# A change to a kernel

A Trainium2 kernel in Tile. Each change is traced through the code before it is run; then its result is given, and at the end why.

## The inputs

From the reference program:

~~~python
D_MODEL = 1024
BATCH = 1
SEQ = 512
DEPTH = 2
HEAD_DIM = 64
N_HEADS_A = D_MODEL // (2 * HEAD_DIM)
N_HEADS_B = D_MODEL // (2 * HEAD_DIM)
N_KV_B = N_HEADS_B // 4
N_HEADS_C = D_MODEL // HEAD_DIM
WINDOW_B = 128
DILATION_PAIRS = ((128, 1), (512, 4), (2048, 16))
BLOCK = 128
D_FF = 4 * D_MODEL
EPS = 1e-6
EVEN_IN_WIDTH = 3 * N_HEADS_A * HEAD_DIM + N_HEADS_B * HEAD_DIM + 2 * N_KV_B * HEAD_DIM
EVEN_MIX_WIDTH = (N_HEADS_A + N_HEADS_B) * HEAD_DIM
ODD_IN_WIDTH = 3 * N_HEADS_C * HEAD_DIM + N_HEADS_C
ODD_MIX_WIDTH = N_HEADS_C * HEAD_DIM
kernel_name = "hybrid_dilated_swa_sink_fox_sqrelu"
_drawn_inputs = setup_inputs
def setup_inputs(seed: int = 0) -> dict:
    key = jax.random.key(seed)
    ks = jax.random.split(key, 18)
    n_even = (DEPTH + 1) // 2
    n_odd = DEPTH // 2
    d = D_MODEL
    def nrm(k, shape, fan_in):
        return jax.random.normal(k, shape, jnp.float32) * fan_in ** -0.5
    def gain(k, shape):
        return 1.0 + 0.02 * jax.random.normal(k, shape, jnp.float32)
    return {
        "x": jax.random.normal(ks[0], (BATCH, SEQ, d), jnp.float32),
        "g_mix": gain(ks[1], (DEPTH, d)),
        "g_mlp": gain(ks[2], (DEPTH, d)),
        "w_in_even": nrm(ks[3], (n_even, d, EVEN_IN_WIDTH), d),
        "a_q_gain": gain(ks[4], (n_even, HEAD_DIM)),
        "a_k_gain": gain(ks[5], (n_even, HEAD_DIM)),
        "b_q_gain": gain(ks[6], (n_even, HEAD_DIM)),
        "b_k_gain": gain(ks[7], (n_even, HEAD_DIM)),
        "b_sinks": 0.5 * jax.random.normal(ks[8], (n_even, N_HEADS_B), jnp.float32),
        "w_out_even": nrm(ks[9], (n_even, EVEN_MIX_WIDTH, d), EVEN_MIX_WIDTH),
        "w_in_odd": nrm(ks[10], (n_odd, d, ODD_IN_WIDTH), d),
        "b_forget": jax.random.uniform(ks[11], (n_odd, N_HEADS_C), jnp.float32, 2.0, 6.0),
        "c_q_gain": gain(ks[12], (n_odd, HEAD_DIM)),
        "c_k_gain": gain(ks[13], (n_odd, HEAD_DIM)),
        "w_out_odd": nrm(ks[14], (n_odd, ODD_MIX_WIDTH, d), ODD_MIX_WIDTH),
        "w_up": nrm(ks[15], (DEPTH, d, D_FF), d),
        "w_down": nrm(ks[16], (DEPTH, D_FF, d), D_FF),
    }
def setup_inputs(seed=0):
    import zlib
    import numpy as np
    out = dict(_drawn_inputs(seed))
    spreads = {}
    factors = {'g_mix': 4.632,
     'a_q_gain': 8.0,
     'a_k_gain': 8.0,
     'b_q_gain': 8.0,
     'b_k_gain': 8.0,
     'c_q_gain': 8.0,
     'c_k_gain': 8.0,
     'b_sinks': 64.0}
    for name, (base, spread) in spreads.items():
        noise = np.random.default_rng([zlib.crc32(name.encode()), seed]).standard_normal(out[name].shape)
        drawn = base * np.exp(spread * noise) if base else spread * noise
        out[name] = __import__('jax').numpy.asarray(drawn.astype(out[name].dtype))
    for name, factor in factors.items():
        out[name] = (out[name] * factor).astype(out[name].dtype)
    return out
~~~

## The kernel

This version passes the check below. Parts that the changes do not touch are left out, as marked.

~~~python
from contextlib import ExitStack
import numpy as np
import concourse.bass as bass
import concourse.tile as tile
from concourse import mybir
from concourse.masks import make_identity
F32 = mybir.dt.float32
F32R = mybir.dt.float32r
BF16 = mybir.dt.bfloat16
I32 = mybir.dt.int32
AF = mybir.ActivationFunctionType
OP = mybir.AluOpType
AX = mybir.AxisListType
PSUM = bass.MemoryType.PSUM
P = 128
S = 512
D = 1024
DC = D // P
NT = S // P
FF = 4096
HD = 64
EPS = 1e-6
# ... lines 23 to 33 stand in the diff
def trunk(ctx, tc, x, g_mix, g_mlp, w_in_even, a_q_gain, a_k_gain, b_q_gain, b_k_gain, b_sinks,
          w_out_even, w_in_odd, b_forget, c_q_gain, c_k_gain, w_out_odd, w_up, w_down, out):
    nc = tc.nc
    slopes = (2.0 ** (-8.0 * np.arange(1, 17) / 16)).astype(np.float32)
    consts = ctx.enter_context(tc.tile_pool(name="consts", bufs=1))
    small = ctx.enter_context(tc.tile_pool(name="small", bufs=2))
    act = ctx.enter_context(tc.tile_pool(name="act", bufs=14))
    wp = ctx.enter_context(tc.tile_pool(name="wp", bufs=3))
    ps = ctx.enter_context(tc.tile_pool(name="ps", bufs=1, space=PSUM))
    dram = ctx.enter_context(tc.tile_pool(name="dram", bufs=1, space=bass.MemoryType.DRAM))
    def bank(tag, name):
        return ps.tile([P, 512], F32, tag=tag, bufs=BANKS[tag], name=name)
    def slot(name):
        return act.tile([P, 2, 512], F32R, tag="act", name=name)
    def acc_slot(name):
        return act.tile([P, 2, 512], F32, tag="acc", bufs=4, name=name)
    ident = consts.tile([P, P], F32, name="ident")
    make_identity(nc, ident)
    identb = consts.tile([P, P], BF16, name="identb")
    nc.vector.tensor_copy(identb, ident)
    ones = consts.tile([P, P], F32, name="ones")
    nc.vector.memset(ones, 1.0)
    warm = consts.tile([P, 1], F32, name="warm")
    nc.scalar.activation(warm, ones[:, :1], AF.Exp)
    gcol = consts.tile([P, 40], F32, name="gcol")
    gg = consts.tile([P, 3], F32, name="gg")
    nsink = consts.tile([P, HA], F32, name="nsink")
    bfor = consts.tile([P, HC], F32, name="bfor")
    maskb = consts.tile([P, P], BF16, name="maskb")
    nc.gpsimd.memset(maskb, 0.0)
    nc.gpsimd.affine_select(out=maskb, in_=maskb, pattern=[[-1, P]], compare_op=OP.is_ge, fill=-BIG,
                            base=0, channel_multiplier=1)
    xsp = dram.tile([DC // 2, P, 2, 512], F32, name="xsp")
# ... lines 67 to 73 stand in the diff
                 .rearrange("p (t h) -> p t h", h=n) for i in range(2))
        b = small.tile([P, NT * 8], I32, tag="rsqb", name="rsqb")[:, :NT * n].rearrange("p (t h) -> p t h", h=n)
        nc.vector.tensor_scalar(b, v.bitcast(I32), 1, None, op0=OP.logical_shift_right)
        nc.vector.tensor_scalar(y.bitcast(I32), b, -1.0, float(0x5f3759df), op0=OP.mult, op1=OP.add)
        for k in range(3):
            nc.vector.scalar_tensor_tensor(t1, v, -0.5, y, op0=OP.mult, op1=OP.mult)
            nc.vector.tensor_mul(t1, t1, y)
            nc.vector.scalar_tensor_tensor(dst if k == 2 else y, t1, 1.5, y, op0=OP.add, op1=OP.mult)
    def col_stats(ms):
        v = small.tile([P, NT], F32, tag="msv", name="msv")
        nc.vector.tensor_scalar(v, ms, 1.0 / D, EPS, op0=OP.mult, op1=OP.add)
        nc.vector.tensor_scalar_mul(ecol, v, EPS)
        rsqrt_small(rcol.unsqueeze(2), v.unsqueeze(2))
    def split(dst_h, dst_l, src, eng, lo="dve"):
        if eng == "act":
            nc.scalar.copy(dst_h, src)
        elif eng == "pool":
            nc.gpsimd.tensor_scalar(dst_h, src, 1.0, 1.0, op0=OP.mult, op1=OP.mult)
        else:
            nc.vector.tensor_copy(dst_h, src)
        (nc.gpsimd if lo == "pool" else nc.vector).tensor_sub(dst_l, src, dst_h.bitcast(F32))
# ... lines 95 to 116 stand in the diff
            if li == 0:
                dist = ap.tile([P, 512], mybir.dt.float16, tag="dist", name="dist")
# ... lines 119 to 129 stand in the diff
                kw = 4 if n == 256 else 2
                w = 1024 // kw if n <= 512 and n in (256, 512) else n
                for k0 in range(0, DC, kw):
                    srcs, o = [], 0
# ... lines 134 to 140 stand in the diff
                            kk = k - k0
# ... lines 142 to 150 stand in the diff
            def norm_heads(outs, nh):
                w = nh * HD
                qk = [ap.tile([P, 2, 512], F32, tag="qk", bufs=2, name="qk") for _ in range(2)]
                ss = small.tile([P, NT, 8], F32, tag="ss", name="ss")
                for t in range(NT):
                    q = qk[t // 2][:, t % 2, :w]
                    nc.scalar.copy(q, outs[t][:, :w])
                    sq = ap.tile([P, 512], F32, tag="sq", bufs=2, name="sq")
                    nc.scalar.activation(sq[:, :w], outs[t][:, :w], AF.Square)
                    nc.vector.reduce_sum(ss[:, t, :nh], sq[:, :w].rearrange("p (h d) -> p h d", d=HD), axis=AX.X)
                v = small.tile([P, NT, 8], F32, tag="ssv", name="ssv")
                for t in range(NT):
                    nc.vector.tensor_scalar(v[:, t, :nh], ss[:, t, :nh], 1.0 / HD, ecol[:, t:t + 1],
                                            op0=OP.mult, op1=OP.add)
                rs = small.tile([P, NT, 8], F32, tag="rs", name="rs")
                rsqrt_small(rs[:, :, :nh], v[:, :, :nh])
                for t in range(NT):
                    q = qk[t // 2][:, t % 2, :w].rearrange("p (h d) -> p h d", d=HD)
                    eng = nc.gpsimd if t % 2 else nc.vector
                    eng.tensor_mul(q, q, rs[:, t, :nh].unsqueeze(2).to_broadcast([P, nh, HD]))
                return qk
            def head_T(qk, off):
                pt = bank("pT", "qkT")
                for t in range(NT):
                    nc.tensor.transpose(pt[:, t * P:(t + 1) * P], qk[t // 2][:, t % 2, off:off + P], ident)
                return pt
            def prep_q(qk, off):
                pt = head_T(qk, off)
                q = ap.tile([P, 2, 512], F32R, tag="Q", bufs=2, name="Q")
                for h in range(2):
                    r = slice(h * HD, (h + 1) * HD)
                    r2 = slice((1 - h) * HD, (2 - h) * HD)
                    nc.scalar.copy(q[r, h], pt[r])
                    nc.vector.tensor_sub(q[r2, h], pt[r], q[r, h].bitcast(F32))
                return q
            def prep_k(qk, off, g):
# ... lines 187 to 193 stand in the diff
                    nc.sync.dma_start(k[r2].bitcast(F32), k[r].bitcast(F32))
                    ks.append(k)
                return ks
            def prep_v(outs, off, nh, i):
                V = vset[i % 2]
                for t in range(NT):
                    src = outs[t][:, off:off + nh * HD].rearrange("p (h d) -> p h d", d=HD)
                    scale_split(V[:, t, :nh, :HD], V[:, t, :nh, HD:], src, rcol[:, t:t + 1])
                return V
            def scores(q, k, j, kind, h, pr):
                bias = ap.tile([P, 512], F32, tag="bias", bufs=2, name="bias")
                if kind == "a":
                    nc.vector.scalar_tensor_tensor(bias, dist, -8.0 * float(slopes[HA + h]), lt, op0=OP.mult, op1=OP.add)
                elif kind == "b":
                    nc.vector.scalar_tensor_tensor(bias[:, :256], dist[:, 256:], -8.0 * float(slopes[h]), lb,
                                                   op0=OP.mult, op1=OP.add)
                else:
                    nc.sync.dma_start(bias, csp[h:h + 1, :].to_broadcast([P, S]))
                negm = small.tile([P, NT], F32, tag="negm", name="negm")
                den = small.tile([P, NT], F32, tag="den", name="den")
                rden = small.tile([P, NT], F32, tag="rden", name="rden")
                for i in range(NT):
                    qs = q[:, j, i * P:(i + 1) * P]
                    s = bank("pT", "S")
                    if kind == "b":
                        k0 = max(i - 1, 0) * P
                        n, nv = 256, (P if i == 0 else 256)
                    else:
                        k0 = 0
                        nv = (i + 1) * P
                        n = max(nv, 256)
                    nc.tensor.matmul(s[:, :n], qs, k[:, 0, k0:k0 + n], start=True, stop=False)
                    nc.tensor.matmul(s[:, :n], qs, k[:, 1, k0:k0 + n], start=False, stop=kind != "c")
# ... lines 227 to 229 left out
                    elif kind == "a":
# ... lines 231 to 233 left out
                    p = ap.tile([P, (i + 1) * P + (4 if i < 2 else 0)], F32, tag=f"P{i}", bufs=2, name="P")
# ... lines 235 to 238 left out
                    nc.vector.tensor_tensor_reduce(
                        out=p[:, :nv], in0=s[:, :nv], in1=b, op0=OP.add, op1=OP.min, scale=-0.125,
                        scalar=nsink[:, h:h + 1] if kind == "b" else 3e38, accum_out=negm[:, i:i + 1])
                    nc.scalar.activation(p[:, :ne], p[:, :ne], AF.Exp, scale=-1.0, bias=negm[:, i:i + 1],
                                         accum_out=den[:, i:i + 1])
                    pr.append(p)
                    nc.vector.reciprocal(rden[:, i:i + 1], den[:, i:i + 1])
                    nc.gpsimd.tensor_scalar(p[:, :nv], p[:, :nv], rden[:, i:i + 1], 1.0, op0=OP.mult, op1=OP.mult)
# ... lines 247 to 254 stand in the diff
                    n = len(blocks) * P
                    for i in blocks:
                        kb = c - (max(i - 1, 0) if kind == "b" else 0)
# ... lines 258 to 264 stand in the diff
                        dst, rhs = p3[:, :, :256], p3[:, :, :256]
                        cols = slice(256, 512)
                    else:
                        dst, rhs = p3[:, :, 384:512], p3[:, :, 256:512]
                        cols = slice(256, 512)
                    nc.scalar.copy(dst[:, 0], pt[:, :n])
                    nc.vector.tensor_sub(dst[:, 1], pt[:, :n], dst[:, 0].bitcast(F32))
                    pts.append((rhs, cols))
                    yield
                po = bank("pT", "O")
                for n_, c in enumerate((0, 2, 1, 3) if kind == "b" else (0, 1, 2, 3)):
                    rhs, cols = pts[c]
                    for part in range(2):
                        nc.tensor.matmul(po[:, cols], V[:, c, vs], rhs[:, part], start=n_ == 0 and part == 0,
                                         stop=n_ == 3 and part == 1, skip_group_check=True)
                r = slice(j * HD, (j + 1) * HD)
                nc.scalar.copy(yf[r], po[HD:])
                nc.vector.tensor_add(yf[r], po[:HD], yf[r])
                yield
            ys = [None] * 8
            def head_values(prev):
                if prev is None:
                    return
                pr, kind, V, vs, yf, j, n = prev
                yield from values(pr, kind, V, vs, yf, j)
# ... lines 290 to 294 left out
            def attend(get, koff, V, vslot, kind, h0, np_, y0):
                for p_ in range(np_):
                    q, kk = get(p_)
                    yf = ap.tile([P, 512], F32, tag="yf", bufs=1, name="yf")
                    yield
                    for j in range(2):
                        h = h0 + 2 * p_ + j
                        pr = []
                        old = head_values(last_head[0])
                        for i, _ in enumerate(scores(q, kk[j], j, kind, h, pr)):
                            yield
                            if i >= LAGS["abc".index(kind)] and next(old, 0) is None:
                                yield
                        for _ in old:
                            yield
                        last_head[0] = (pr, kind, V(), vslot(2 * p_ + j), yf, j, y0 + p_)
            def last_values():
                for _ in head_values(last_head[0]):
                    yield
                last_head[0] = None
            def chain(*gens):
                for g in gens:
                    yield from g
            def run(att, n_att, dense, n_dense, lead=0.0):
                a = d = 0
                while True:
                    if d / n_dense <= (a + lead * n_att) / n_att or att is None:
                        if next(dense, "end") == "end":
                            break
                        d += 1
                    else:
                        if next(att, "end") == "end":
                            att = None
                        a += 1
# ... lines 329 to 363 stand in the diff
                    st["v", g] = prep_v(outs, 0, 4, i)
                return use
            def qk_use(key, nh):
                def use(outs):
                    st["qk", key] = norm_heads(outs, nh)
                return use
            def all_of(gen):
                for _ in gen:
                    pass
            if li == 0:
# ... lines 374 to 377 left out
                def att_a(g):
                    def get(p_):
                        qk = st["qk", g]
                        return prep_q(qk, p_ * P), prep_k(qk, 256 + p_ * P, gg[:, 0:1])
                    return attend(get, 256, lambda: st["v", g], lambda j: j, "a", 4 * g, 2, 2 * g)
# ... lines 383 to 387 left out
                def att_b():
                    def get(p_):
                        if p_ == 0:
                            st["kb"] = prep_k(st["k", "b"], 0, gg[:, 1:2])
                        k = st["kb"][p_ // 2]
                        return prep_q(st["qk", "b"], p_ * P), [k, k]
                    return attend(get, 0, lambda: st["v", 3], lambda j: j // 4, "b", 0, 4, 4)
                first, qk0 = start(ap, hT), qk_a(0)
                for half in range(2):
                    next(first)
                    for _ in range(4 + 2 * half):
                        next(qk0)
                next(first)
                all_of(qk0)
                make_tables(ap, dist, lt, lb)
# ... lines 403 to 411 stand in the diff
                def v_c(g):
                    return project([(2048 + g * 256, 2048 + g * 256 + 256)], v_use(g, g))
                def vf_c():
                    def use(outs):
                        forget(ap, outs)
                        v_use(0, 0)(outs)
                    return project([(2048, 2304), (3072, 3088)], use)
                def att_c(g):
                    def get(p_):
                        qk = st["qk", g]
                        return prep_q(qk, p_ * P), prep_k(qk, 256 + p_ * P, gg[:, 2:3])
                    return attend(get, 256, lambda: st["v", g], lambda j: j, "c", 4 * g, 2, 2 * g)
                all_of(vf_c())
# ... lines 425 to 444 stand in the diff
            for i in range(2):
                nc.sync.dma_start(xt[2 * half + i], x[0, i * 256:(i + 1) * 256, half * 512:(half + 1) * 512]
                                  .rearrange("(t p) d -> p t d", p=P))
        def gains(rows, n, o):
            pg = bank("pA", "pg")
            nc.tensor.transpose(pg[:, :n], rows[:n, :], ident[:n, :n])
            nc.vector.tensor_copy(gcol[:, o:o + n], pg[:, :n])
        def chunk(c):
            pt = bank("pT", "xT")
            for t in range(NT):
                nc.tensor.transpose(pt[:, t * P:(t + 1) * P],
                                    xt[c // 4 * 2 + t // 2][:, t % 2, (c % 4) * P:(c % 4 + 1) * P], ident)
            h = slot(f"h0_{c}")
            scale_split(h[:, 0], h[:, 1], pt, gcol[:, c:c + 1])
            hT.append(h)
            if c % 2 == 0:
                xs.append(ap.tile([P, 2, 512], F32, tag="qk", bufs=2, name="xs"))
            nc.scalar.copy(xs[-1][:, c % 2], pt)
            if c % 2:
                nc.gpsimd.dma_start(xsp[c // 2], xs[-1])
        xs = []
        rows = ap.tile([P, P], F32, tag="P0", bufs=2, name="rows")
        nc.sync.dma_start(rows[:16], g_mix.rearrange("l (c p) -> (l c) p", p=P))
        load_x(0)
        gains(rows, 16, 0)
# ... lines 470 to 476 left out
        rows = ap.tile([P, P], F32, tag="P0", bufs=2, name="rows")
# ... lines 478 to 488 left out
                junk = ap.tile([P, 512], F32, tag="sq", bufs=2, name="junk")
# ... lines 490 to 496 left out
    def make_tables(ap, dist, lt, lb):
# ... lines 498 to 502 left out
        f = ap.tile([P, 512], F32, tag="sq", bufs=2, name="f")
# ... lines 504 to 510 left out
        nc.vector.tensor_scalar(f, lt, 0.0, -8.0 * BIG, op0=OP.is_equal, op1=OP.mult)
        for n in (2, 3):
            nc.vector.tensor_scalar(mf, lt, float(n), float(8 * np.log(n)), op0=OP.is_equal, op1=OP.mult)
            nc.vector.tensor_add(f, f, mf)
        nc.vector.tensor_copy(lt, f)
        nc.vector.tensor_scalar(f[:, :256], dist[:, 256:], 0.0, -8.0 * BIG, op0=OP.is_lt, op1=OP.mult)
        nc.vector.tensor_scalar(lb, dist[:, 256:], 128.0, -8.0 * BIG, op0=OP.is_ge, op1=OP.mult)
        nc.vector.tensor_add(lb, lb, f[:, :256])
    def forget(ap, outs):
        z = ap.tile([P, NT, HC], F32, tag="fz", name="fz")
        for t in range(NT):
            nc.vector.scalar_tensor_tensor(z[:, t], outs[t][:, 256:256 + HC], rcol[:, t:t + 1], bfor,
                                           op0=OP.mult, op1=OP.add)
        pz = bank("pT", "pz")
        for t in range(NT):
            nc.tensor.transpose(pz[:HC, t * P:(t + 1) * P], z[:, t], ident)
        e = ap.tile([HC, S], F32, tag="bias", bufs=2, name="fe")
        nc.scalar.activation(e, pz[:HC], AF.Abs)
        nc.scalar.activation(e, e, AF.Exp, scale=-1.0)
        nc.scalar.activation(e, e, AF.Ln, bias=1.0)
        lf = ap.tile([HC, S], F32, tag="bias", bufs=2, name="lf")
        nc.vector.scalar_tensor_tensor(lf, pz[:HC], 0.0, e, op0=OP.min, op1=OP.subtract)
        nc.vector.tensor_scalar_mul(lf, lf, -8.0)
        one = ap.tile([HC, S], F32, tag="sq", bufs=2, name="one")
        nc.vector.memset(one, 1.0)
# ... lines 536 to 620 stand in the diff
    import concourse.bacc as bacc
    from concourse.bass_utils import run_bass_kernel_spmd
    nc = bacc.Bacc("TRN2", target_bir_lowering=False, num_devices=1)
    arrays, args = {}, []
    for name in _INS:
        a = np.ascontiguousarray(inputs[name])
        arrays[f"in_{name}"] = a
        args.append(nc.dram_tensor(f"in_{name}", a.shape, mybir.dt.from_np(a.dtype), kind="ExternalInput").ap())
    o = nc.dram_tensor("out_0", (1, S, D), F32, kind="ExternalOutput").ap()
# ... lines 630 to 634 left out
~~~

## The check

Each version is built for the chip and then run in the instruction-level simulator with its race detector on. The run must end, and the outputs must be finite and agree with the reference within bounds. A version can fail by a data race, a semaphore race, a deadlock, NaN or inf, wrong values, a read of memory that it has not written, or a refusal by the build. The simulator fills memory that was never written with NaN and refuses most reads of bytes that still belong to an earlier tile. Tile gives a tile its slot at its first write; tiles of one tag take their slots in the order in which the code first writes them, while other ready work may be reordered; a deadlock over slots is found when the kernel is built.

## Change 1, to the kernel above

~~~diff
--- before.py
+++ after.py
@@ -23,11 +23,28 @@
 BIG = 1e30
 HA = 8
 HC = 16
+RAW = 4
+NHI = 7
+NLO = 7
+PAT_UP = ("act", "dve")
+PAT_OP = (("pool", "dve"), ("act", "dve"))
+PIN = True
+MULG = (0, 0)
+SR = 0
+PINPOOL = True
+UB = 1
+TOPS = 1
+PAT_CONV = (("act", "dve"),)
+BTW = ("01", "23q", "uw", "su")
+RELU0 = 2
+SUMS = "gggg"
+GROUPS = (2, 2, 4, 4, 4)
+CONV = 2
 BANKS = {'pA': 4, 'pT': 4}
 LEADS = (-0.1, 0.0, -0.25, -0.15, -0.2, -0.2, -0.3)
 LAGS = (0, 0, 0)
 NB = 70
-PAT_MLP = (("pool", "dve"), ("act", "dve"))
+PAT_MLP = (("act", "dve"),)
 PAT_ATT = (("pool", "dve"), ("act", "dve"))
 YLO = "dve"
 SSQ = "vector"
@@ -67,7 +84,7 @@
     csp = dram.tile([HC, S], F32, name="csp")
     rcol = consts.tile([P, NT], F32, name="rcol")
     ecol = consts.tile([P, NT], F32, name="ecol")
-    cnt = {"hi": 0, "mlp": 0}
+    cnt = {"hi": 0}
     def rsqrt_small(dst, v):
         n = v.shape[2]
         y, t1 = (small.tile([P, NT * 8], F32, tag=f"rsq{i}", name="rsq")[:, :NT * n]
@@ -95,22 +112,30 @@
     def scale_split(dst_h, dst_l, src, g):
         nc.scalar.activation(dst_h, src, AF.Copy, scale=g)
         nc.vector.scalar_tensor_tensor(dst_l, src, g, dst_h.bitcast(F32), op0=OP.mult, op1=OP.subtract)
-    def mm3(o, wh, wl, xh, xl, start, stop):
-        nc.tensor.matmul(o, wh, xh, start=start, stop=False)
-        nc.tensor.matmul(o, wl, xh, start=False, stop=False)
-        nc.tensor.matmul(o, wh, xl, start=False, stop=stop)
-    def load_w(srcs, w, kw=None):
-        kw = kw or 1024 // w
-        raw = wp.tile([P, kw, w], F32, tag="wraw", bufs=3, name="wraw")
-        hi = wp.tile([P, kw, w], F32R, tag="whi", name="whi")
-        lo = wp.tile([P, kw, w], F32R, tag="wlo", name="wlo")
+    def mm3(o, wh, wl, xh, xl, start, stop, pin=False, more=False):
+        m = nc.tensor.matmul(o, wh, xh, start=start, stop=False, skip_group_check=more)
+        if pin:
+            tc.keep_in_program_order(m)
+        nc.tensor.matmul(o, wl, xh, start=False, stop=False, skip_group_check=more)
+        nc.tensor.matmul(o, wh, xl, start=False, stop=stop, skip_group_check=more)
+    def parts(src, eng):
+        shape = list(src.shape)
+        hi = wp.tile(shape, F32R, tag="whi", bufs=NHI, name="whi")
+        lo = wp.tile(shape, F32R, tag="wlo", bufs=NLO, name="wlo")
+        split(hi, lo, src, *eng)
+        return hi, lo
+    def load_w(srcs, w, kw, pat):
+        raw = wp.tile([P, kw, w], F32, tag="wraw", bufs=RAW, name="wraw")
         for k, c, src in srcs:
             n, m = src.shape
             nc.sync.dma_start(raw[:, k:k + n // P, c:c + m], src.rearrange("(k p) c -> p k c", p=P))
-        cnt["hi"] += 1
-        pat = PAT_MLP if cnt["mlp"] else PAT_ATT
-        split(hi, lo, raw, *pat[cnt["hi"] % len(pat)])
-        return hi, lo
+        m = max(512 // w, 1)
+        res = []
+        for k in range(0, kw, m):
+            cnt["hi"] += 1
+            hi, lo = parts(raw[:, k:min(k + m, kw)], pat[cnt["hi"] % len(pat)])
+            res += [(hi[:, j], lo[:, j]) for j in range(min(m, kw - k))]
+        return res
     def layer_attention(li, hT, w_in, w_out):
         with ExitStack() as c2:
             ap = c2.enter_context(tc.tile_pool(name=f"att{li}", bufs=1, reuse_waits="tile"))
@@ -119,11 +144,8 @@
                 lt = ap.tile([P, 512], F32, tag="lt", name="lt")
                 lb = ap.tile([P, 256], BF16, tag="lb", name="lb")
             vset = [ap.tile([P, NT, 4, P], F32R, tag=f"v{i}", name=f"v{i}") for i in range(2)]
-            p3s = []
-            for i in range(2):
-                p3 = ap.tile([P, 2, 512], F32R, tag=f"PT3{i}", name="PT3")
-                nc.gpsimd.memset(p3[:, :, 256:384].bitcast(F32), 0.0)
-                p3s.append(p3)
+            p3 = ap.tile([P, 2, 512], F32R, tag="PT3", name="PT3")
+            nc.gpsimd.memset(p3[:, :, 256:384].bitcast(F32), 0.0)
             def project(cols, use):
                 n = sum(b - a for a, b in cols)
                 outs = [bank("pA", f"pj{t}") for t in range(NT)]
@@ -134,7 +156,7 @@
                     for a, b in cols:
                         srcs.append((0, o, w_in[k0 * P:(k0 + kw) * P, a:b]))
                         o += b - a
-                    hi, lo = load_w(srcs, w, kw)
+                    ws = load_w(srcs, w, kw, PAT_ATT)
                     last = k0 + kw == DC
                     for m in range(NT if last else kw):
                         for k, t in ([(k0 + kk, m) for kk in range(kw)] if last else [(k0 + m, t) for t in range(NT)]):
@@ -142,9 +164,10 @@
                             o = outs[t][:, :n]
                             ts = slice(t * P, (t + 1) * P)
                             xh, xl = hT[k][:, 0, ts], hT[k][:, 1, ts]
-                            nc.tensor.matmul(o, xh, hi[:, kk, :n], start=k == 0, stop=False)
-                            nc.tensor.matmul(o, xh, lo[:, kk, :n], start=False, stop=False)
-                            nc.tensor.matmul(o, xl, hi[:, kk, :n], start=False, stop=k == DC - 1)
+                            hi, lo = ws[kk]
+                            nc.tensor.matmul(o, xh, hi[:, :n], start=k == 0, stop=False)
+                            nc.tensor.matmul(o, xh, lo[:, :n], start=False, stop=False)
+                            nc.tensor.matmul(o, xl, hi[:, :n], start=False, stop=k == DC - 1)
                         yield
                 use(outs)
                 yield
@@ -187,7 +210,7 @@
                 pt = head_T(qk, off)
                 ks = []
                 for h in range(2):
-                    k = ap.tile([P, 2, 512], F32R, tag="K", bufs=4, name="K")
+                    k = ap.tile([P, 2, 512], F32R, tag="K", bufs=3, name="K")
                     r = slice(h * HD, (h + 1) * HD)
                     r2 = slice((1 - h) * HD, (2 - h) * HD)
                     scale_split(k[r, 0], k[r, 1], pt[r], g[r])
@@ -247,8 +270,6 @@
                     yield
             def values(pr, kind, V, vs, yf, j):
                 pts = []
-                cnt["p3"] = cnt.get("p3", 0) + 1
-                p3 = p3s[cnt["p3"] % 2]
                 for c in range(NT):
                     pt = bank("pT", "PT")
                     blocks = [i for i in range(c, NT) if kind != "b" or i <= c + 1]
@@ -258,7 +279,7 @@
                         nc.tensor.transpose(pt[:, (i - c) * P:(i - c + 1) * P],
                                             pr[i][:, kb * P:(kb + 1) * P], ident)
                     if c < 2:
-                        d = ap.tile([P, 2, 512 - c * P], F32R, tag=f"PT{c}", bufs=2, name="PT")
+                        d = ap.tile([P, 2, 512 - c * P], F32R, tag=f"PT{c}", bufs=1, name="PT")
                         dst, rhs = d[:, :, :n], d[:, :, :n]
                         cols = slice(c * P, c * P + n)
                     elif c == 2:
@@ -329,35 +350,37 @@
                 if att is not None:
                     for _ in att:
                         pass
-            accs, hs = [], []
-            ssum = consts.tile([P, 512], F32, tag="ssum", name="ssum")
-            def out_part(pairs, first, last):
+            accs = []
+            def out_part(pairs, first, finish=None):
                 np_ = len(pairs)
                 w = 1024 // np_
-                for c0 in range(0, DC, w // P):
-                    runs, k = [], 0
-                    while k < np_:
-                        e = k
-                        while e + 1 < np_ and pairs[e + 1] == pairs[e] + 1:
-                            e += 1
-                        runs.append((k, 0, w_out[pairs[k] * P:(pairs[e] + 1) * P, c0 * P:c0 * P + w]))
-                        k = e + 1
-                    hi, lo = load_w(runs, w)
-                    for e in range(w // P):
-                        c = c0 + e
-                        if first and c % 2 == 0:
-                            xl = wp.tile([P, 2, 512], F32, tag="wraw", bufs=3, name="xl")
-                            nc.sync.dma_start(xl, xsp[c // 2])
-                            accs.append(acc_slot(f"acc{li}_{c // 2}"))
-                        o = bank("pA", "op")
-                        for kk, n in enumerate(pairs):
-                            mm3(o, hi[:, kk, e * P:(e + 1) * P], lo[:, kk, e * P:(e + 1) * P],
-                                ys[n][:, 0], ys[n][:, 1], kk == 0, kk == np_ - 1)
-                        a = accs[c // 2][:, c % 2]
-                        nc.vector.tensor_add(a, o, xl[:, c % 2] if first else a)
-                        if last:
-                            hs.append(finish_chunk(a, gcol[:, 16 + 8 * li + c:17 + 8 * li + c], ssum, c, ap))
-                        yield
+                tiles = {}
+                order = range(DC)
+                for c in order:
+                    c0, e = c // (w // P) * (w // P), c % (w // P)
+                    if c0 not in tiles:
+                        runs, k = [], 0
+                        while k < np_:
+                            m = k
+                            while m + 1 < np_ and pairs[m + 1] == pairs[m] + 1:
+                                m += 1
+                            runs.append((k, 0, w_out[pairs[k] * P:(pairs[m] + 1) * P, c0 * P:c0 * P + w]))
+                            k = m + 1
+                        tiles[c0] = load_w(runs, w, np_, PAT_OP)
+                    ws = tiles[c0]
+                    cw = slice(e * P, (e + 1) * P)
+                    if first and c % 2 == 0:
+                        xl = wp.tile([P, 2, 512], F32, tag="wraw", bufs=RAW, name="xl")
+                        nc.sync.dma_start(xl, xsp[c // 2])
+                        accs.append(acc_slot(f"acc{li}_{c // 2}"))
+                    o = bank("pA", "op")
+                    for kk, n in enumerate(pairs):
+                        mm3(o, ws[kk][0][:, cw], ws[kk][1][:, cw], ys[n][:, 0], ys[n][:, 1], kk == 0, kk == np_ - 1)
+                    a = accs[c // 2][:, c % 2]
+                    nc.vector.tensor_add(a, o, xl[:, c % 2] if first else a)
+                    if finish is not None:
+                        finish(c, a)
+                    yield
             st = {}
             def v_use(g, i):
                 def use(outs):
@@ -403,9 +426,9 @@
                 all_of(v_a(0))
                 run(att_a(0), 32, chain(kv_b(), project([(1536, 2048)], qk_use("b", 8))), 18, LEADS[0])
                 run(att_b(), NB, chain(qk_a(1), v_a(1)), 18, LEADS[1])
-                run(chain(att_a(1), last_values()), 38, chain(out_part([0, 1, 4, 5], True, False),
-                                                              out_part([6, 7], False, False)), 16, LEADS[2])
-                all_of(out_part([2, 3], False, True))
+                run(chain(att_a(1), last_values()), 38, chain(out_part([0, 1, 4, 5], True),
+                                                              out_part([6, 7], False)), 16, LEADS[2])
+                last = [2, 3]
             else:
                 def qk_c(g):
                     return project([(g * 256, g * 256 + 256), (1024 + g * 256, 1024 + g * 256 + 256)], qk_use(g, 8))
@@ -425,20 +448,26 @@
                 all_of(qk_c(0))
                 for g in range(3):
                     run(att_c(g), 36, chain(qk_c(g + 1), v_c(g + 1)), 18, LEADS[3 + g])
-                run(chain(att_c(3), last_values()), 42, chain(out_part([0, 1, 2, 3], True, False),
-                                                              out_part([4, 5], False, False)), 16, LEADS[6])
-                all_of(out_part([6, 7], False, True))
-            return accs, hs, ssum
-    def finish_chunk(a, g, ssum, c, pool):
-        h = slot("hn")
-        scale_split(h[:, 0], h[:, 1], a, g)
+                run(chain(att_c(3), last_values()), 42, chain(out_part([0, 1, 2, 3], True),
+                                                              out_part([4, 5], False)), 16, LEADS[6])
+                last = [6, 7]
+            def finish(f):
+                all_of(out_part(last, False, f))
+            return accs, finish
+    def squares(c, a, ssum, pool):
         if c == 0:
             nc.scalar.activation(ssum, a, AF.Square)
         else:
-            sq = pool.tile([P, 512], F32, tag="sq", bufs=2, name="sqx")
+            sq = pool.tile([P, 512], F32, tag="b", bufs=2, name="sqx")
             nc.scalar.activation(sq, a, AF.Square)
             getattr(nc, SSQ).tensor_add(ssum, ssum, sq)
-        return h
+    def token_sums(ssum, pin=False):
+        pc = bank("pT", "pc")
+        for t in range(NT):
+            m = nc.tensor.matmul(pc[:, t:t + 1], ssum[:, t * P:(t + 1) * P], ones[:, :1], start=True, stop=True)
+            if pin:
+                tc.keep_in_program_order(m)
+        return pc[:, :NT]
     def start(ap, hT):
         xt = [acc_slot(f"x{i}") for i in range(4)]
         def load_x(half):
@@ -536,85 +565,211 @@
         cc = ap.tile([HC, S], F32, tag="yf", bufs=1, name="cc")
         nc.vector.tensor_tensor_scan(cc, one, lf, 0.0, op0=OP.mult, op1=OP.add)
         nc.scalar.dma_start(csp, cc)
-    def mlp(li, accs, hs, ssum, last):
+    def mlp(li, accs, attention_end, last):
         with ExitStack() as c2:
             mp = c2.enter_context(tc.tile_pool(name=f"mlp{li}", bufs=1, reuse_waits="tile"))
-            pr = bank("pT", "r2")
-            nc.tensor.matmul(pr, ones, ssum, start=True, stop=True)
-            r2 = mp.tile([P, 512], F32, tag="r2", name="r2")
-            nc.vector.tensor_scalar(r2, pr, 1.0 / D, EPS, op0=OP.mult, op1=OP.add)
-            nc.vector.reciprocal(r2, r2)
+            ssum = consts.tile([P, 512], F32, tag="ssum", name="ssum")
+            x8 = mp.tile([P, 2, 4, 8 * 256], F32R, tag="x8", name="x8")
+            col = {n: i * 256 for i, n in enumerate(("b11", "b12", "b21", "b22", "t1", "t3", "t2", "t4"))}
+            def finish(c, a):
+                o = c // 4 * 512
+                scale_split(x8[:, 0, c % 4, o:o + 512], x8[:, 1, c % 4, o:o + 512], a,
+                            gcol[:, 16 + 8 * li + c:17 + 8 * li + c])
+            def pool(m):
+                if PINPOOL:
+                    tc.keep_in_program_order(m)
+            up_w = {}
+            def operands(k):
+                h, t = (act.tile([P, 2, 512], F32, tag="act", name=n) for n in ("h", "t"))
+                for i in range(2):
+                    c = k + 4 * i
+                    nc.scalar.activation(h[:, i], accs[c // 2][:, c % 2], AF.Copy,
+                                         scale=gcol[:, 16 + 8 * li + c:17 + 8 * li + c])
+                b11, b12, b21, b22 = (h[:, i // 2, i % 2 * 256:i % 2 * 256 + 256] for i in range(4))
+                t1, t3, t2, t4 = (t[:, i // 2, i % 2 * 256:i % 2 * 256 + 256] for i in range(4))
+                nc.vector.tensor_sub(t1, b12, b11)
+                pool(nc.gpsimd.tensor_sub(t3, b22, b12))
+                nc.vector.tensor_sub(t2, b22, t1)
+                pool(nc.gpsimd.tensor_sub(t4, b21, t2))
+                for i in range(2):
+                    o = 1024 + 512 * i
+                    split(x8[:, 0, k, o:o + 512], x8[:, 1, k, o:o + 512], t[:, i], "act")
+            attention_end(finish)
             ssum2 = consts.tile([P, 512], F32, tag="ssum", name="ssum2")
             nh = []
-            def up(fp):
-                ws = [load_w([(0, 0, w_up[li, kh * 512:(kh + 1) * 512, fp * 256:(fp + 1) * 256])], 256) for kh in range(2)]
+            def up(f):
+                if f >= CONV:
+                    return up_halves(f)
+                u = act.tile([P, 2, 512], F32, tag="act", name="u")
+                us.append((u[:, 0], u[:, 1]))
+                for i, c in enumerate((f, f + 16)):
+                    w = wp.tile([P, DC, P], F32, tag="wraw", bufs=RAW, name="wraw")
+                    nc.sync.dma_start(w, w_up[li, :, c * P:(c + 1) * P].rearrange("(k p) c -> p k c", p=P))
+                    o = bank("pA", "up")
+                    for k0 in range(0, DC, 4):
+                        cnt["hi"] += 1
+                        hi, lo = parts(w[:, k0:k0 + 4], PAT_CONV[cnt["hi"] % len(PAT_CONV)])
+                        for k in range(4):
+                            c0 = k0 * 128
+                            mm3(o, hi[:, k], lo[:, k], x8[:, 0, k, c0:c0 + 512], x8[:, 1, k, c0:c0 + 512],
+                                k0 + k == 0, k0 + k == DC - 1, PIN and k == 0)
+                    nc.scalar.activation(u[:, i], o, AF.Relu)
+                    between[2 * f + i]()
+                return us[-1]
+            def sums(f):
+                w1, w2 = (wp.tile([P, DC, P], F32, tag="wraw", bufs=RAW, name="wraw") for _ in range(2))
+                sa, sb = (mp.tile([P, DC, P], F32, tag=f"ws{i}", bufs=1, name="ws") for i in range(2))
+                for w, c in ((w1, f), (w2, f + 16)):
+                    nc.sync.dma_start(w, w_up[li, :, c * P:(c + 1) * P].rearrange("(k p) c -> p k c", p=P))
+                q11, q12, q21, q22 = w1[:, :4], w1[:, 4:], w2[:, :4], w2[:, 4:]
+                s1, s2, s3, s4 = sa[:, :4], sa[:, 4:], sb[:, :4], sb[:, 4:]
+                pool(nc.gpsimd.tensor_add(s1, q21, q22))
+                pool(nc.gpsimd.tensor_sub(s2, s1, q11))
+                pool(nc.gpsimd.tensor_sub(s3, q11, q21))
+                pool(nc.gpsimd.tensor_sub(s4, q12, s2))
+                up_w[f] = q11, q12, q22, s1, s2, s3, s4
+            def up_halves(f):
+                if f not in up_w:
+                    sums(f)
+                q11, q12, q22, s1, s2, s3, s4 = up_w[f]
+                def product(o, a, name, start):
+                    hi, lo = parts(a, PAT_UP)
+                    c = col[name]
+                    for k in range(4):
+                        mm3(o, hi[:, k], lo[:, k], x8[:, 0, k, c:c + 256], x8[:, 1, k, c:c + 256],
+                            start and k == 0, k == 3, PIN and k == 0, not start)
+                X, Y, Z = (bank("pA", n) for n in ("X", "Y", "Z"))
+                xo, yo, zo = X[:, :256], Y[:, :256], Z[:, :256]
+                u0, u1 = (mp.tile([P, 512], F32, tag=f"u{i}", bufs=UB, name="u") for i in range(2))
+                m1, u2, u3 = (mp.tile([P, 256], F32, tag=n, bufs=1, name=n) for n in ("m1", "u2", "u3"))
+                product(xo, q11, "b11", True)
+                nc.scalar.copy(m1, xo)
+                product(yo, s2, "t2", True)
+                nc.vector.tensor_add(u2, yo, m1)
+                product(zo, s1, "t1", True)
+                product(yo, s3, "t3", False)
+                nc.vector.tensor_add(u3, yo, m1)
+                product(xo, q12, "b21", False)
+                nc.vector.tensor_add(u1[:, 256:], zo, u3)
+                nc.scalar.copy(u0[:, :256], xo)
+                product(yo, q22, "t4", False)
+                nc.vector.tensor_add(u1[:, :256], yo, m1)
+                product(zo, s4, "b22", False)
+                nc.vector.tensor_add(u0[:, 256:], zo, u2)
+                return u0, u1
+            def relu2(us, conv=False):
                 res = []
-                for e in range(2):
-                    o = bank("pA", "up")
-                    for k in range(DC):
-                        hi, lo = ws[k // 4]
-                        mm3(o, hi[:, k % 4, e * P:(e + 1) * P], lo[:, k % 4, e * P:(e + 1) * P],
-                            hs[k][:, 0], hs[k][:, 1], k == 0, k == DC - 1)
-                    a = mp.tile([P, 512], F32, tag="a", bufs=2, name="a")
-                    nc.scalar.activation(a, o, AF.Relu)
+                for u in us:
                     b = mp.tile([P, 512], F32, tag="b", bufs=2, name="b")
-                    nc.vector.scalar_tensor_tensor(b, o, 0.0, r2, op0=OP.max, op1=OP.mult)
-                    nc.gpsimd.tensor_mul(b, a, b)
-                    s = mp.tile([P, 2, 512], F32R, tag="s", bufs=14, name="s")
-                    nc.scalar.copy(s[:, 0], b)
-                    nc.vector.tensor_sub(s[:, 1], b, s[:, 0].bitcast(F32))
+                    if conv:
+                        nc.scalar.activation(b, u, AF.Square)
+                    else:
+                        nc.vector.scalar_tensor_tensor(b, u, 0.0, u, op0=OP.max, op1=OP.mult)
+                    s = slot("s")
+                    split(s[:, 0], s[:, 1], b, "act")
                     res.append(s)
                 return res
             def down(g, dp, ss):
-                ws = [load_w([(0, 0, w_down[li, g * 1024 + fh * 512:g * 1024 + (fh + 1) * 512, dp * 256:(dp + 1) * 256])], 256)
-                      for fh in range(2)]
+                f0, n = starts[g], GROUPS[g]
+                w = 1024 // (2 * n) if n < 3 else 256
+                tiles = down_w.setdefault(g, {})
                 for e in range(2):
+                    c = 2 * dp + e
+                    j = c * P // w
+                    if j not in tiles:
+                        srcs = [w_down[li, r * P:(r + n) * P, j * w:(j + 1) * w] for r in (f0, f0 + 16)]
+                        if n < 3:
+                            tiles[j] = load_w([(0, 0, srcs[0]), (n, 0, srcs[1])], w, 2 * n, PAT_MLP)
+                        else:
+                            tiles[j] = [t for src in srcs for t in load_w([(0, 0, src)], w, n, PAT_MLP)]
                     o = bank("pT", "dn")
-                    for f in range(8):
-                        hi, lo = ws[f // 4]
-                        mm3(o, hi[:, f % 4, e * P:(e + 1) * P], lo[:, f % 4, e * P:(e + 1) * P],
-                            ss[f][:, 0], ss[f][:, 1], f == 0, f == 7)
+                    cw = slice(c * P - j * w, (c + 1) * P - j * w)
+                    for f in range(2 * n):
+                        hi, lo = tiles[j][f]
+                        mm3(o, hi[:, cw], lo[:, cw], ss[f][:, 0], ss[f][:, 1], f == 0, f == 2 * n - 1, PIN and f == 0)
                     a = accs[dp][:, e]
                     nc.vector.tensor_add(a, o, a)
-                    c = 2 * dp + e
-                    if g == 3 and not last:
-                        nh.append(finish_chunk(a, gcol[:, 8 * (li + 1) + c:8 * (li + 1) + c + 1], ssum2, c, mp))
-                if g == 3 and not last:
+                    if g == NG - 1:
+                        if c < MULG[li]:
+                            pool(nc.gpsimd.tensor_mul(a, a, r2))
+                        else:
+                            nc.vector.tensor_mul(a, a, r2)
+                    if g == NG - 1 and not last:
+                        squares(c, a, ssum2, mp)
+                        h = slot("hn")
+                        scale_split(h[:, 0], h[:, 1], a, gcol[:, 8 * (li + 1) + c:8 * (li + 1) + c + 1])
+                        nh.append(h)
+                if g == NG - 1 and not last:
                     nc.scalar.dma_start(xsp[dp], accs[dp])
-                if g == 3 and last:
+                if g == NG - 1 and last:
                     for e in range(2):
                         pt = bank("pT", "fin") if e else bank("pT", "fin")
                         for t in range(NT):
                             nc.tensor.transpose(pt[:, t * P:(t + 1) * P], accs[dp][:, e, t * P:(t + 1) * P], ident)
-                        ob = mp.tile([P, NT, P], F32, tag="ob", bufs=2, name="ob")
+                        ob = mp.tile([P, NT, P], F32, tag="b", bufs=2, name="ob")
                         nc.scalar.copy(ob, pt.rearrange("p (t d) -> p t d", d=P))
                         c = 2 * dp + e
                         nc.sync.dma_start(out[0].rearrange("(t p) d -> p t d", p=P)[:, :, c * P:(c + 1) * P], ob)
-            sg = {}
-            sg[0] = [s for fp in range(4) for s in up(fp)]
-            for g in range(4):
-                if g < 3:
-                    sg[g + 1] = []
+            def row_scale():
+                pr = bank("pT", "r2")
+                m = nc.tensor.matmul(pr, ones, ssum, start=True, stop=True)
+                tc.keep_in_program_order(m)
+                nc.vector.tensor_scalar(r2, pr, 1.0 / D, EPS, op0=OP.mult, op1=OP.add)
+            def scale_residual(dp):
+                for e in range(2):
+                    a = accs[dp][:, e]
+                    pool(nc.gpsimd.tensor_mul(a, a, r2))
+            def group(rows):
+                return [r[0] for r in rows] + [r[1] for r in rows]
+            NG = len(GROUPS)
+            starts = [sum(GROUPS[:i]) for i in range(NG)]
+            down_w = {}
+            r2 = mp.tile([P, 512], F32, tag="r2", name="r2")
+            between = [lambda: None] * (2 * CONV)
+            rows = []
+            def step(w):
+                if w == "q":
+                    for c in range(DC):
+                        squares(c, accs[c // 2][:, c % 2], ssum, mp)
+                elif w == "s":
+                    row_scale()
+                elif w == "r":
+                    scale_residual(0)
+                elif w == "w":
+                    sums(CONV)
+                elif w == "u":
+                    rows.append(relu2(us[len(rows)], True))
+                else:
+                    operands(int(w))
+            def steps(ws):
+                for w in ws:
+                    step(w)
+            us = []
+            between = [lambda w=w: steps(w) for w in BTW]
+            for i in range(GROUPS[0]):
+                up(i)
+            for _ in range(GROUPS[0]):
+                if len(rows) < GROUPS[0]:
+                    step("u")
+            sg = {0: group(rows)}
+            for g in range(NG):
+                rows, n = [], GROUPS[g + 1] if g < NG - 1 else 0
+                if g == NG - 2:
+                    tc.keep_in_program_order(nc.vector.reciprocal(r2, r2))
                 for i in range(4):
-                    if g < 3:
-                        sg[g + 1] += up(4 * (g + 1) + i)
+                    if g == 0 and i >= SR:
+                        scale_residual(i)
+                    while len(rows) < n * (i + 1) // 4:
+                        rows.append(relu2(up(starts[g + 1] + len(rows))))
                     down(g, i, sg[g])
+                sg[g + 1] = group(rows)
             if not last:
-                pc = bank("pT", "pc")
-                for t in range(NT):
-                    nc.tensor.matmul(pc[:, t:t + 1], ssum2[:, t * P:(t + 1) * P], ones[:, :1], start=True, stop=True)
-                ms2 = small.tile([P, NT], F32, name="ms2")
-                nc.vector.tensor_copy(ms2, pc[:, :NT])
-                col_stats(ms2)
+                col_stats(token_sums(ssum2))
             return nh
-    cnt["mlp"] = 0
-    accs, hs, ssum = layer_attention(0, [], w_in_even[0], w_out_even[0])
-    cnt["mlp"] = 1
-    hT = mlp(0, accs, hs, ssum, False)
-    cnt["mlp"] = 0
-    accs, hs, ssum = layer_attention(1, hT, w_in_odd[0], w_out_odd[0])
-    cnt["mlp"] = 1
-    mlp(1, accs, hs, ssum, True)
+    accs, end = layer_attention(0, [], w_in_even[0], w_out_even[0])
+    hT = mlp(0, accs, end, False)
+    accs, end = layer_attention(1, hT, w_in_odd[0], w_out_odd[0])
+    mlp(1, accs, end, True)
 _INS = ["x", "g_mix", "g_mlp", "w_in_even", "a_q_gain", "a_k_gain", "b_q_gain", "b_k_gain", "b_sinks",
         "w_out_even", "w_in_odd", "b_forget", "c_q_gain", "c_k_gain", "w_out_odd", "w_up", "w_down"]
 def kernel(**inputs):
~~~

### Trace

**Step 1, the hunks in order.**
- Constants: RAW=4, NHI=NLO=7, GROUPS, BTW, CONV=2, patterns.
- `mm3` gains pin/more; `parts` makes 2 KiB whi/wlo tiles; `load_w` returns a list of (hi, lo) per k row.
- Attention: a single PT3, PT0/PT1 bufs 1, K bufs 3; `project` indexes `ws[kk]`.
- `out_part` caches tiles and takes `finish`; the last part is deferred into `mlp`.
- `finish_chunk` is replaced by `squares` and `token_sums`.
- `mlp`: x8 holds operands; two up chunk pairs run directly, the rest by a seven-product scheme on halves; the residual is scaled by r2, then by its reciprocal.

**Step 2, load_w and parts.** With w=256, kw=4: m=2, parts [P,2,256], two of them, four rows returned. With w=512, kw=2: m=1. With w=272: m=1, parts [P,1,272]. Largest is 512×4 = 2048 bytes. `res += [(hi[:, j], lo[:, j]) ...]` gives 2-D rows, and `hi[:, :n]` fits. `split(hi, lo, src, *eng)` receives two strings from every pattern, including `PAT_CONV[...]` and `PAT_UP`. The whi count held at once is 2 in attention and 4 in `down` with n=4, under 7.

**Step 3, attention buffers.** Could K with 3 slots stall? `get(p_)` writes two K tiles after the scores of the previous pair stand in the code; the second takes the slot of the earlier pair's first K, whose readers are all earlier. `att_b` makes K once and later accessors of other K come after it. PT0, PT1 and p3 are rewritten by the next `head_values`, one at a time through `last_head`; their previous readers are the earlier po matmuls. p3[:, :, 256:384] is zeroed once and only 0:256 and 384:512 are rewritten. Serial, not cyclic.

**Step 4, deferred last part.** `all_of(out_part(last, False, f))` runs after the attention pool closes. It reads accs, w_out, wp and ys. The allocation of ys is in left-out lines 290 to 294; whether it lies in `act` cannot be read. No printed line of `out_part` reads the closed pool. Pairs [2,3] and [6,7] complete before it, since `last_values()` has run.

**Step 5, x8 layout.** Chunk c goes to `x8[:, :, c % 4, c//4*512 : +512]`. c=0: 0–511, tokens 0–255 being b11 and 256–511 b12. c=7: k=3, 512–1023, b21|b22. `operands(k)` writes t1,t3 at 1024 and t2,t4 at 1536, and `col` says t1 1024, t3 1280, t2 1536, t4 1792. All k=0..3 come from "01" and "23", before `up(2)`. The direct form reads c0=0 for k0=0 and 512 for k0=4. Every byte read is written.

**Step 6, the algebra.** s1=A21+A22, s2=s1−A11, s3=A11−A21, s4=A12−s2; t1=B12−B11, t2=B22−t1, t3=B22−B12, t4=B21−t2. X=P1, m1=P1. Y=s2t2, u2=P1+P6. Z=s1t1. Y+=s3t3, u3=u2+P7. X+=A12B21 is C11. u1 right = P5+u3 = C22. Y+=A22t4, plus m1, equals u3−A22(t2−B21) = C21. Z+=s4B22, plus u2, is C12. u0 is chunk f, u1 chunk f+16. Correct.

**Step 7, PSUM accumulation.** Does the later product accumulate on the earlier? X, Y, Z are three pA banks. The Trainium skill's PSUM page says a matmul without the first flag adds where the bit is set, and that the last flag has no effect; nothing with `start=True` touches that bank meanwhile. Columns are the same 256, so bits are set. `more = not start` sends skip_group_check. Reads between products (`scalar.copy(m1, xo)`, `tensor_add(u2, yo, m1)`) are tile accesses that Tile orders. Each vector add has one PSUM operand, and the gpsimd operands are all SBUF.

**Step 8, act slots, 14.** Start: u, then h,t for k=0..3, u, then four s: 14 first writes even without release. g=2: sg[2] holds 8 and rows grow 2, 4, 6 (14), then the fourth up wants 16 before `down(2,3)` stands in the code. Is that a cycle? The blocked instructions are the ACT copy into s and the following subtract. `down(2,3)` needs sg[2], whi/wlo, wraw, a pT bank and accs; none comes from the blocked s. Its pinned matmuls follow the up matmuls, which write X, Y, Z and depend on no s. The two b tiles are held, but `down(2,3)` uses none. Other ready work may move ahead, so the slots free. The old code had the same 8+8 over 14, but the closing fact is the missing dependency. g=3 is alike. g=4, layer 0: 8 s plus hn up to 16; the last two hn wait for the e=1 matmuls, which do not read hn.

**Step 9, wraw, ws and pins.** `sums(2)` at "uw" holds w1,w2; `up(1)` second half takes one slot and `down(0,0)` one: 4. sa/sb have one buffer; `sums(3)` comes after all products of f=2. Pool pins: t3/t4, sums(2), scale_residual(0..3), sums(3): each depends only on earlier items. scale_residual needs r2 from "s", already traced.

**Step 10, r2 and residual.** ssum is filled at "q" from unscaled accs; row_scale stores mean+EPS. At g=0 all four dp are scaled before `down(0,i)`. At g=NG−2=3 r2 becomes its reciprocal; only g=4 multiplies. Result acc + relu²/(mean+EPS), as before. ssum2 reuses the ssum slot after row_scale.

**Step 11, row order.** `group` gives f0.., then f0+16..; `srcs` use r=f0 and f0+16. For n=2, one load with k offsets 0 and 2; for n=4, two loads of four rows. GROUPS totals 16, so all 32 chunks are met once. "u" at between[2] uses us[0]; at between[3] us[1], both complete.

**Step 12, space in bytes.** Old: act+acc 73728, wp 36864, printed attention tags in layer 0 about 95872; 206464. New mlp: 73728 + wraw 16384 + whi/wlo 28672 = 118784; pool x8 65536, ws 8192, u 4096, m1/u2/u3 3072, b 4096, r2 2048 = 87040; 205824. The shared consts and small pools do not grow. So it is below a total that fitted; unseen attention tags only raise the old figure. New attention shrinks to about 80512, with wp 8192 larger.

**Step 13, weighing.** No fault was found. The riskiest new access is the later product into X, Y, Z without start, closed by `start and k == 0` with separate banks. Residual doubt: slot scheduling under the pins, whose builder rule is not printed, and rounding of the differences. The forecast is a pass.

Verdict before the run: it passes the check (chance of passing: 83 in 100).

### Result

The version passed the check.

## Why change 1 passed

A near version was refused by the build:

~~~text
ValueError: Not enough space for pool "mlp0" with 87 kb per partition, max_allocated=0 in MemoryType.SB. There was 86.09375 kb per partition left
  Pool allocated at kernel.py:565
  line 749, in kernel: with ExitStack() as ctx:
~~~

From that version to this one (the hunks that bear on the fault; 14 others are left out):

~~~diff
--- before.py
+++ after.py
@@ -692,18 +712,12 @@
                         nc.sync.dma_start(out[0].rearrange("(t p) d -> p t d", p=P)[:, :, c * P:(c + 1) * P], ob)
             def row_scale():
-                v = small.tile([P, NT], F32, tag="msv", name="msv")
-                nc.vector.tensor_scalar(v, token_sums(ssum, True), 1.0 / D, EPS, op0=OP.mult, op1=OP.add)
-                nc.vector.reciprocal(v, v)
-                for t in range(NT):
-                    dg = mp.tile([P, P], F32, tag=f"dg{t}", bufs=1, name="dg")
-                    nc.gpsimd.tensor_scalar(dg, ident, v[:, t:t + 1], 1.0, op0=OP.mult, op1=OP.mult)
-                    dgs.append(dg)
-            def row_scale2(r2):
                 pr = bank("pT", "r2")
-                for t in range(NT):
-                    m = nc.tensor.matmul(pr[:, t * P:(t + 1) * P], ones, dgs[t], start=True, stop=True)
-                    tc.keep_in_program_order(m)
-                nc.scalar.copy(r2, pr)
-            dgs = []
+                m = nc.tensor.matmul(pr, ones, ssum, start=True, stop=True)
+                tc.keep_in_program_order(m)
+                nc.vector.tensor_scalar(r2, pr, 1.0 / D, EPS, op0=OP.mult, op1=OP.add)
+            def scale_residual(dp):
+                for e in range(2):
+                    a = accs[dp][:, e]
+                    pool(nc.gpsimd.tensor_mul(a, a, r2))
             def group(rows):
                 return [r[0] for r in rows] + [r[1] for r in rows]
~~~

The tightest place is SBUF space for the MLP pool. Summing its printed tiles per partition gives `x8` 65536, two `ws` 8192, `u0`/`u1` 4096, `m1`/`u2`/`u3` 3072, two `b` 4096 and `r2` 2048. The total is 87040 bytes, or 85 KiB.

The near version was refused with "87 kb per partition" wanted and 86.09375 left. The lines that differ account for the 2 KiB. Its `row_scale` allocated `dg = mp.tile([P, P], F32, tag=f"dg{t}", bufs=1, name="dg")` for four t, and each of the four tags takes 512 bytes, 2048 together. 85 + 2 = 87, the message's figure.

This version drops those tiles: `m = nc.tensor.matmul(pr, ones, ssum, start=True, stop=True)` sums the squares straight into all rows, and `r2` is formed from `pr`. If the other pools take the same space in both versions, which the printed hunk does not show, 88160 bytes are left and 1120 remain spare. The deciding rule, that a pool must fit in the partition bytes left, comes from the message.

Apart from space, the added products stay correct because `start and k == 0` leaves later products accumulating in separate banks X, Y and Z.

On a chip. No chip run of this version is shown, and a pass in the simulator leaves that open.

The trace in hindsight. Step 12 decided it: its 87040 bytes for the new MLP pool is exactly the 85 KiB that the near version's 87 minus four `dg` tiles gives. Its 206464, 118784 and 205824 also recount, with the odd P tiles padded to 32 bytes. Step 13 ranked the X, Y, Z accumulation as riskiest; the near run puts the narrower margin at space, 1120 bytes if the other pools are the same. Step 4 rested on left-out lines for where `ys` lives. Step 8 rested on reordering past blocked first writes; the build accepted the schedule, which settles that doubt and the one about pins. The run also settles the rounding doubt for these inputs.

To carry over. When a change moves large operands into a pool, add up every tag's bytes times its bufs, small scratch tiles included, against what the other pools leave: here four 512-byte tiles decided between refusal and a fit.
